# A change to a kernel

A Trainium2 kernel in raw Bass. Each change is traced through the code before it is run; then its result is given, and at the end why.

## The inputs

From the reference program:

~~~python
D_MODEL = 2048
BATCH = 1
SEQ = 128
DEPTH = 1
DEC_BATCH = 1
DEC_SEQ = 256
PAST_LEN = 128
GRID_W = 64
HEAD_DIM = 128
H_A = 6
KV_A = 2
H_B = 6
KV_B = 2
WINDOW = 128
H_C = 4
NOPE_DIM = 128
ROPE_DIM = 64
V_DIM = 128
KV_RANK = 256
MIX_WIDTH = H_A * HEAD_DIM + H_B * HEAD_DIM + H_C * V_DIM
N_GROUPS = 4
EXPERTS_PER_GROUP = 8
N_EXPERTS = N_GROUPS * EXPERTS_PER_GROUP
TOP_K = 2
D_EXPERT = 512
Q_BLOCK = 128
MOE_BLOCK = 128
RMS_EPS = 1e-6
ROPE_THETA = 10000.0
NEG_INF = -1e30
PROJ_SIZES = (H_A * HEAD_DIM, KV_A * HEAD_DIM, KV_A * HEAD_DIM,
              H_B * HEAD_DIM, KV_B * HEAD_DIM, KV_B * HEAD_DIM,
              H_C * (NOPE_DIM + ROPE_DIM), KV_RANK, ROPE_DIM)
PROJ_WIDTH = sum(PROJ_SIZES)
PROJ_SPLITS = tuple(sum(PROJ_SIZES[:i + 1]) for i in range(len(PROJ_SIZES) - 1))
kernel_name = "hybrid_diffusion_prefix_trunk_step"
~~~

The reference program's inputs, by name, type and shape:

~~~text
x_prompt: float32 [1, 128, 2048]
x_sample: float32 [1, 256, 2048]
cache_a_k: float32 [1, 1, 128, 2, 128]
cache_a_v: float32 [1, 1, 128, 2, 128]
cache_b_k: float32 [1, 1, 128, 2, 128]
cache_b_v: float32 [1, 1, 128, 2, 128]
cache_c_kv: float32 [1, 1, 128, 256]
cache_c_krope: float32 [1, 1, 128, 64]
c: float32 [1, 2048]
c_ctx: float32 [2048]
g_attn: float32 [1, 2048]
g_ffn: float32 [1, 2048]
w_mod: float32 [1, 2048, 12288]
b_mod: float32 [1, 12288]
w_in: float32 [1, 2048, 3648]
a_qn: float32 [1, 128]
a_kn: float32 [1, 128]
b_qn: float32 [1, 128]
b_kn: float32 [1, 128]
b_sink: float32 [1, 6]
c_kvn: float32 [1, 256]
w_ukv: float32 [1, 256, 1024]
c_qn: float32 [1, 192]
c_kn: float32 [1, 192]
w_o: float32 [1, 2048, 2048]
w_rg: float32 [1, 2048, 4]
b_rg: float32 [1, 4]
w_re: float32 [1, 2048, 32]
b_re: float32 [1, 32]
w1: float32 [1, 32, 2048, 512]
w3: float32 [1, 32, 2048, 512]
w2: float32 [1, 32, 512, 2048]
~~~

## The kernel

This version passes the check below. Parts that the changes do not touch are left out, as marked.

~~~python
from contextlib import ExitStack
import concourse.bass as bass
import numpy as np
from concourse import mybir
F32 = mybir.dt.float32
I32 = mybir.dt.int32
BF16 = mybir.dt.bfloat16
ACT = mybir.ActivationFunctionType
ALU = mybir.AluOpType
AX = mybir.AxisListType.X
P = 128
D = 2048
TILES = 3
T = TILES * P
KD = D // P
# ... lines 16 to 26 left out
TOP_K = 2
FF = 512
CAP = 64
MAX_Q = T // CAP
MAX_PAIRS = (EXPERTS + (T * TOP_K - EXPERTS) // CAP + 1) // 2
PAIRS = MAX_PAIRS + 1
ITEMS = 2 * PAIRS
ASSIGN = TOP_K * TILES
# ... lines 35 to 40 left out
BACKS = 4 * TILES
# ... lines 42 to 49 left out
SH1, SC1, G1, SH2, SC2, G2 = range(6)
FIRST_GROUPS = (SC1, SH1)
OUT_ORDER = [(0, 0), (0, 1), (0, 2), (1, 0), (1, 1), (1, 2), (2, 0), (2, 1), (3, 0), (3, 1), (2, 2), (3, 2)]
LATER_GROUPS = (G1, SH2, SC2, G2)
def const_layout():
    at, out = 0, {}
    for name, n in (("ident", P), ("ones", P), ("tri_b", P // 2), ("ones_b", P // 2), ("mask", 2 * P), ("cos", 2 * 64), ("sin", 2 * 64),
# ... lines 57 to 63 stand in the diff
    return out, at
def constants():
    lay, n = const_layout()
    c = np.zeros((P, n + T), np.float32)
    def put(name, v):
        at, w = lay[name]
        c[:, at:at + w] = np.asarray(v, np.float32).reshape(-1, w)
    p = np.arange(P)
    put("ident", np.eye(P))
    put("ones", np.ones((P, P)))
    def put_b(name, v):
        at, w = lay[name]
        top = np.ascontiguousarray(np.asarray(v, np.float32).reshape(P, 2 * w)).view(np.uint32) >> 16
# ... lines 77 to 84 stand in the diff
    for dim, cn, sn in ((HD, "cos", "sin"), (ROPE, "cosr", "sinr")):
        axis = dim // 2
        inv = np.float32(THETA) ** (-np.arange(0, axis, 2, dtype=np.float32) / np.float32(axis))
        row, col = (tok // GRID_W).astype(np.float32), (tok % GRID_W).astype(np.float32)
        ang = np.concatenate([row[:, None] * inv, col[:, None] * inv], 1).astype(np.float32)
        for name, v in ((cn, np.cos(ang)), (sn, np.sin(ang))):
            put(name, v.reshape(2, P, axis).transpose(1, 0, 2).reshape(P, -1))
    put("tokens", np.arange(T)[None])
    put("items", np.arange(ITEMS)[None])
    put("slots", (p % CAP + 1)[None])
    put("rev32", EXPERTS - np.arange(EXPERTS)[None])
    put("rev4", GROUPS - np.arange(GROUPS)[None])
    put("experts", np.arange(EXPERTS)[None])
    t = np.arange(TILES)[None] * P + p[:, None]
    put("tok", np.repeat(t, TOP_K, 1) - MISSING)
    put("pow", -0.5 * np.ones((P, 4)))
    put("caps", CAP * np.arange(1, MAX_Q)[None])
    put("fold", p[:, None] % 32 == np.arange(3)[None])
    put("pick_sh", (p[:, None] == 0) & (np.arange(3)[None] < 2))
    put("pick_sc", ((p[:, None] == 32) & (np.arange(3)[None] < 2)) | ((p[:, None] == 64) & (np.arange(3)[None] == 2)))
    return c
def plan():
# ... lines 107 to 114 left out
    later = [(g, k) for g in LATER_GROUPS for k in range(KD)]
# ... lines 116 to 199 left out
    for cc in range(4):
# ... lines 201 to 211 left out
def build(nc, ins, outs):
# ... lines 213 to 222 left out
    for s in steps:
# ... lines 224 to 230 left out
        if s[0] == "qk":
            turn_before[s[1]] = last_turn
    early = [jobs.index((name, t)) for name in EARLY for t in range(TILES)]
    in_turn = [n for n in range(n_jobs) if n not in early]
    acc_no = {n: r for r, n in enumerate(in_turn)}
    n_turn = len(in_turn)
    first_b = [u for u, at in enumerate(atts) if at[0] == "B"][0]
    def attention_of(u):
        g, h, t = atts[u]
        keys = slice(0, P) if t == 0 else slice(P, 4 * P)
        tiles = [0] if t == 0 else [1, 2, 3]
        return g, h, t, keys, tiles
    with ExitStack() as ctx:
        def sb(name, shape, dt=F32):
            return ctx.enter_context(nc.sbuf_tensor(name, shape, dt))
        def sem(name):
            return ctx.enter_context(nc.semaphore(name))
        ring = sb("ring", [P, SLOTS, D])
        r1 = sb("r1", [P, TILES * D])
        r2 = sb("r2", [P, TILES * D])
# ... lines 251 to 253 left out
        csil = sb("csil", [P, KD, 3])
        cvec = sb("cvec", [P, 2, KD])
        mod_row = sb("mod_row", [P, 512])
        gain_row = sb("gain_row", [P, 512])
        mod_t = sb("mod_t", [P, 2, KD, 2])
        cols_t = mod_t[:].rearrange("p a k c -> p (a k c)").rearrange("p (a c k) -> p a c k", a=2, c=2)
# ... lines 260 to 262 left out
        gat_now = sb("gat_now", [P, 1], I32)
        w_now = sb("w_now", [P, 1])
        def K(name):
# ... lines 266 to 272 stand in the diff
        qo = r2[:].rearrange("p (t h q) -> p t h q", t=TILES, h=HEADS)
        h2 = xn
        at3 = [0]
        def r3_at(at, *shape):
            n = int(np.prod(shape))
# ... lines 278 to 281 left out
        def r3_next(*shape):
            v = r3_at(at3[0], *shape)
            at3[0] += int(np.prod(shape))
# ... lines 285 to 304 left out
        zero_oh = r3_at(6 * D + 72, (ASSIGN + 1) * EXPERTS // 2).bitcast(BF16).rearrange("p (a e) -> p a e", a=ASSIGN + 1)
# ... lines 306 to 308 left out
        xg, xg_t = r3_at(4096, D), r3_at(6144, KD, P)
# ... lines 310 to 314 left out
        row_tab = r3_next(PAIRS).bitcast(I32)
# ... lines 316 to 318 left out
        oh_tmp = r3_next(ASSIGN, EXPERTS)
        more, more_in, more_ex, zero32 = (r3_next(EXPERTS) for _ in range(4))
        at_item = r3_next(ASSIGN, ITEMS)
        at_slot = r3_next(ASSIGN, P)
        vals = r3_next(ASSIGN, 2, ITEMS)
        over = r3_next(ITEMS - EXPERTS, EXPERTS)
        beyond = r3_next(EXPERTS, MAX_Q - 1)
        eid = r3_next(ITEMS)
        asg = r3_next(12, ASSIGN)
        odd = r3_next(HALF_PAIR)
        n_extra = r3_next(1)
        g_s = r3_next(TILES, GROUPS)
        assert at3[0] <= 8192 + 3072
        ats = [lay["mask"][0]]
        def cst_next(*shape):
            n = int(np.prod(shape))
            v = cst[:, ats[0]:ats[0] + n]
            ats[0] += n
            names = "abcd"[:len(shape)]
            return v.rearrange(f"p ({' '.join(names)}) -> p {' '.join(names)}", **dict(zip(names[:-1], shape[:-1])))
        lg = cst_next(TILES, GROUPS + EXPERTS)
# ... lines 340 to 347 stand in the diff
            v = gains[:, off[0]:off[0] + n]
            off[0] += n
# ... lines 350 to 354 left out
        w_r = gains[:, 0:2 * KD * 36].rearrange("p (c k n) -> p c k n", c=2, k=KD)
# ... lines 356 to 360 left out
        def sm(n):
            v = small[:, s_at[0]:s_at[0] + n]
            s_at[0] += n
            return v
        ss, rstd = ([sm(4) for _ in range(3)] for _ in range(2))
        kr_ss = sm(4)
        mx, nmx, rsum, rinv, esink = ([sm(1), sm(1)] for _ in range(5))
# ... lines 368 to 374 stand in the diff
        n_acc = n_turn + 4 * TILES
        early_bank = (bank[0], bank[1], bank[2], bank[3], bank[6], bank[7])
        xn_banks = (bank[3], bank[6], bank[7], bank[0], bank[1], bank[2])
        first_ps = (bank[4], bank[5])
# ... lines 379 to 385 left out
                return z_ready, in_turn[r - 3] + 1
            return x1_ready, r - 2 - n_turn
# ... lines 388 to 394 stand in the diff
        h2_d = nc.dram_tensor("h2_d", [T, D], F32).ap()
        slot_full = [sem(f"slot_full{i}") for i in range(SLOTS)]
        slot_free = [sem(f"slot_free{i}") for i in range(SLOTS)]
        big_full = [sem(f"big_full{i}") for i in range(BIG)]
        big_free = [sem(f"big_free{i}") for i in range(BIG)]
        cond_in, const_in, gains_in = sem("cond_in"), sem("const_in"), sem("gains_in")
        x_in = [sem(f"x_in{t}") for t in range(TILES)]
        rows_clear, first_rows_in, first_full, first_copied = (sem(n) for n in (
            "rows_clear", "first_rows_in", "first_full", "first_copied"))
        xn_turned, xn_read_a, xn_read_v, early_full = (sem(n) for n in ("xn_turned", "xn_read_a", "xn_read_v", "early_full"))
        cache_k_in, cache_v_in = sem("cache_k_in"), sem("cache_v_in")
        cleared, csil_ready = sem("cleared"), sem("csil_ready")
        row_in, mod_done, mod_read, row_scaled, row_out = (sem(n) for n in (
            "row_in", "mod_done", "mod_read", "row_scaled", "row_out"))
        modt_full, modt_ready = sem("modt_full"), sem("modt_ready")
        ssx_ready, rx_ready, xn_ready = sem("ssx_ready"), sem("rx_ready"), sem("xn_ready")
        tp_full, tp_read = sem("tp_full"), sem("tp_read")
        h_ready = sem("h_ready")
        acc_full = sem("acc_full")
        z_ready, rstd_ready, norm_ready, turned = (sem(n) for n in ("z_ready", "rstd_ready", "norm_ready", "turned"))
        krg_ready, krss_ready = sem("krg_ready"), sem("krss_ready")
        state_out = sem("state_out")
        s_full, nmax_ready, e_ready, p_ready, o_full, o_ready = (sem(n) for n in (
            "s_full", "nmax_ready", "e_ready", "p_ready", "o_full", "o_ready"))
        g1_in, sh2_in, a2_in, xres_in, wr_in = (sem(n) for n in ("g1_in", "sh2_in", "a2_in", "xres_in", "wr_in"))
        x1_ready, ss2_ready, ss2s_ready, r2_ready, h2_ready, h2_out = (sem(n) for n in (
            "x1_ready", "ss2_ready", "ss2s_ready", "r2_ready", "h2_ready", "h2_out"))
        cols_full, cols_read, lg_part = sem("cols_full"), sem("cols_read"), sem("lg_part")
# ... lines 423 to 430 stand in the diff
        oh_ready, rank_full, vals_ready, tab_full, tab_ready = (sem(n) for n in (
            "oh_ready", "rank_full", "vals_ready", "tab_full", "tab_ready"))
        gidx, xg_in, xt_full, xt_read_a, xt_read_v = (sem(n) for n in (
            "gidx", "xg_in", "xt_full", "xt_read_a", "xt_read_v"))
        xg_clear, w_ready = sem("xg_clear"), sem("w_ready")
        h1_full, h3_full, sg_ready, act_ready, at_full, at_read_a, at_read_v = (sem(n) for n in (
            "h1_full", "h3_full", "sg_ready", "act_ready", "at_full", "at_read_a", "at_read_v"))
        y_full, y_read_a, y_read_v = sem("y_full"), sem("y_read_a"), sem("y_read_v")
        tokens_in, y_split, back_full, back_read = (sem(n) for n in ("tokens_in", "y_split", "back_full", "back_read"))
        y_upper, y_rest, y_middle = sem("y_upper"), sem("y_rest"), sem("y_middle")
        g2_in, final_out = sem("g2_in"), sem("final_out")
        v_step, p_step = sem("v_step"), sem("p_step")
        block = ctx.enter_context(nc.Block())
        def rows_in(n):
            return 32 * (n + 1 + (n >= LATER_GROUPS.index(SC2)))
        def unit_source(u, e=0):
            kind = u[0]
            if kind == "mod":
                _, g, k = u
                return (ins["w_mod"][0].rearrange("(p j) n -> p j n", j=KD)[:, k, g * D:(g + 1) * D], (D,))
            if kind == "first":
                _, g, i, m = u
                at = g * D + 512 * i
                return ins["w_mod"][0].rearrange("(p j) n -> p j n", j=KD)[:, 4 * m:4 * m + 4, at:at + 512], (4, 512)
# ... lines 455 to 460 left out
            if kind == "out":
                _, cc, i = u
                return (ins["w_o"][0].rearrange("(j p) n -> p j n", p=P)[:, 4 * i:4 * i + 4, cc * 512:(cc + 1) * 512],
                        (4, 512))
            if kind == "moe0":
                _, n = u
                if n < 16:
                    w = ins["w1" if n < 8 else "w3"][0][n % 2]
                    return w.rearrange("(p j) n -> p j n", j=KD)[:, 4 * (n % 8 // 2):4 * (n % 8 // 2) + 4, :], (4, 512)
# ... lines 470 to 550 left out
        def small_free(u):
            slots = (2 * slot_of(u), 2 * slot_of(u) + 1)
            return [frees[max(m for m in frees if m % SLOTS == slot)] for slot in slots]
        def moe_free(u, m):
            if u in moe_done:
                full, n = moe_done[u]
                return full, m * n + 2 * n
# ... lines 558 to 562 left out
        def _(sp):
            for m, u in enumerate(units):
                slot = m % SLOTS
                if m >= SLOTS:
                    sp.wait_ge(*frees[m - SLOTS])
                src, shape = unit_source(u)
                sp.dma_start(cut(slot, shape), src).then_inc(slot_full[slot], 16)
            for u in range(FIRST_UNITS):
# ... lines 571 to 574 left out
                if u in first_no:
                    sp.wait_ge(*frees[first_no[u] - SLOTS])
                    sp.dma_start(dst, src).then_inc(slot_full[first_no[u] % SLOTS], 16)
                else:
                    if u == EXTRA[0]:
# ... lines 580 to 585 stand in the diff
            e = [sp.value_load(expert_of[0:1, 2 + c:3 + c], min_val=0, max_val=EXPERTS - 1) for c in range(2)]
            for u in range(MOE_UNITS):
                if u < BIG:
                    for free in small_free(u):
                        sp.wait_ge(*free)
                else:
                    sp.wait_ge(*moe_free(u - BIG, 0))
                src, shape = unit_source(("moe", u), e[u % 2])
                sp.dma_start(big_cut(slot_of(u), shape), src).then_inc(big_full[slot_of(u)], 16)
            with sp.Fori(0, n) as m:
                e = [sp.value_load(expert_of[0:1, bass.ds(2 * m + 4 + c, 1)], min_val=0, max_val=EXPERTS - 1)
                     for c in range(2)]
                for u in range(MOE_UNITS):
                    sp.wait_ge(*(moe_free(u + BIG, m) if u < BIG else moe_free(u - BIG, m + 1)))
                    src, shape = unit_source(("moe", u), e[u % 2])
                    sp.dma_start(big_cut(slot_of(u), shape), src).then_inc(big_full[slot_of(u)], 16)
            for k in range(BACKS):
                c, t = k // TILES, k % TILES
                sp.wait_ge(back_read, n * BACKS + BACKS + k + 1)
                cols = slice(c * 512, c * 512 + 512)
                dst = outs["y_prompt"][0] if t == 0 else outs["y_sample"][0, (t - 1) * P:t * P, :]
                sp.dma_start(dst[:, cols], x1[:, t, cols]).then_inc(final_out, 16)
            sp.wait_ge(final_out, 16 * BACKS)
        @block.tensor
        def _(pe):
            def arrived(m):
                pe.wait_ge(slot_full[m % SLOTS], (m // SLOTS + 1) * 16)
            def first_unit(i, c, m):
# ... lines 614 to 616 left out
                if m == 0:
                    if i:
                        pe.wait_ge(modt_ready, 2 * i + c - 1)
                    pe.matmul(ps[0:3, :], K("pick_sh" if c else "pick_sc"), first_rows[:, 512 * i:512 * i + 512],
# ... lines 621 to 680 left out
            def mod_step(g, k):
# ... lines 682 to 689 left out
                mm.then_inc(*((slot_free[m % SLOTS], 1) if k < KD - 1 else (mod_done, 1)))
# ... lines 691 to 701 left out
            def turn_cols(n):
                cc, t = OUT_ORDER[n]
# ... lines 704 to 708 left out
                for i in range(4):
                    mm = pe.transpose(cols_ps[:, i * P:(i + 1) * P], x1[:, t, cc * 512 + i:(cc + 1) * 512:4], ident)
                mm.then_inc(cols_full, 1)
            def logits(n):
                cc, t = OUT_ORDER[n]
# ... lines 714 to 718 left out
                for i in range(4):
                    mm = pe.matmul(lg_ps[t][:, 0:36], x1_cols[n % 2][:, i * P:(i + 1) * P],
                                   w_r[:, min(t, 1), 4 * cc + i, :], start=(cc == 0 and i == 0), stop=(cc == 3 and i == 3))
                mm.then_inc(lg_part, 1)
            def shift_row():
                pe.wait_ge(wr_in, 8 * 16)
                pe.wait_ge(cols_in, 4 * 16)
                for c in range(2):
                    for k in range(KD):
                        mm = pe.matmul(rank_ps[32 * c:32 * c + 1, 256:292], cols_t[:, 1, c, k:k + 1], w_r[:, 0, k, :],
                                       start=(k == 0), stop=(k == KD - 1))
                mm.then_inc(brow_full, 1)
            def spread_row():
                pe.wait_ge(brow_ready, 1)
                for c in range(2):
                    mm = pe.matmul((rank_ps, lg_ps[2])[c][:, 300:336], ones[32 * c:32 * c + 1, :],
                                   bias2[32 * c:32 * c + 1, c, :], start=True, stop=True)
                mm.then_inc(bias_full, 1)
            def tile_rank(t, part):
                a0, cols = 2 * t, slice(64 * t, 64 * t + 64)
                if part == 0:
                    for c in range(a0):
                        mm = pe.matmul(rank_ps[:, cols].rearrange("p (a e) -> p a e", a=2), ones_b,
                                       oh[:, c, :].unsqueeze(1).to_broadcast([P, 2, EXPERTS]), start=(c == 0), stop=False)
                    return mm
                pe.wait_ge(oh_ready, t + 1)
                pe.matmul(rank_ps[:, cols].rearrange("p (a e) -> p a e", a=2), ones_b, zero_oh[:, 0:a0 + 2:a0 + 1, :],
# ... lines 746 to 756 stand in the diff
                if s[0] == "mod":
                    mod_step(s[1], s[2])
                elif s[0] == "proj" and s[1] not in early:
# ... lines 760 to 762 left out
                    for i in range(4):
# ... lines 764 to 766 left out
                        for j in range(4):
                            k = 4 * i + j
                            mm = pe.matmul(acc[a % 3][:, 0:w], h_t[:, k, t * P:(t + 1) * P], wu[:, j, :],
                                           start=(k == 0), stop=(k == KD - 1))
                        if i == 3:
                            mm.then_inc(acc_full, 1)
                        elif t == TILES - 1:
# ... lines 774 to 840 left out
                elif s[0] == "pv":
# ... lines 842 to 847 left out
                    for i, tt in enumerate(tiles):
# ... lines 849 to 852 left out
                elif s[0] == "out":
                    _, cc, t = s
                    acc_wait(a)
                    if cc == 0 and t == 0:
                        pe.wait_ge(o_ready, n_atts)
                    no = OUT_ORDER.index((cc, t))
                    for i in range(4):
                        m = unit_no[("out", cc, i)]
                        arrived(m)
                        wu = cut(m % SLOTS, (4, 512))
                        for j in range(4):
                            k = 4 * i + j
                            mm = pe.matmul(acc[a % 3][:, :], qo[:, t, k, :], wu[:, j, :],
                                           start=(k == 0), stop=(k == KD - 1))
                        if i == 3:
                            mm.then_inc(acc_full, 1)
                        elif t == TILES - 1:
# ... lines 870 to 880 left out
            tile_rank(0, 1)
            tile_rank(1, 0)
# ... lines 883 to 894 stand in the diff
            def turn_x(half):
                for b in range(2):
                    for i in range(4):
                        j = 8 * half + 4 * b + i
                        mm = pe.transpose(xt_ps[2 * half + b][:, i * P:(i + 1) * P], xg[:, j::KD], ident)
                mm.then_inc(xt_full, 1)
            def back(i, k):
                c, t = k // TILES, k % TILES
# ... lines 903 to 915 left out
            def first_arrived(u):
                if u in first_no:
                    arrived(first_no[u])
# ... lines 919 to 925 stand in the diff
                turn_x(1)
            def turn_act(m):
                pe.wait_ge(act_ready, m + 2)
                for q in range(4):
                    mm = pe.transpose((h1_ps, h3_ps)[q // 2][:, q % 2 * P:(q % 2 + 1) * P], act[:, q::4], ident)
# ... lines 931 to 940 stand in the diff
                        pe.wait_ge(*((xt_read_a, j // 8 + 1) if j % 8 == 0 else (xt_read_v, j // 8 + 1)))
                    for c in range(2):
# ... lines 943 to 945 left out
                    for c in range(2):
                        u = 8 * w + j // 4 * 2 + c
                        mm = pe.matmul(ps[64 * c:64 * c + 64, :], xg_t[:, j, 64 * c:64 * c + 64],
                                       first_place(u)[:, j % 4 * 512:j % 4 * 512 + 512], start=(j == 0), stop=(j == KD - 1))
# ... lines 950 to 958 left out
                if w == 0:
                    pe.wait_ge(vals_ready, 1)
                    for c in range(ASSIGN):
                        mm = pe.matmul(tab_ps[:, 0:2 * ITEMS], at_slot[:, c, :], vals[:, c, :, :].rearrange("p v i -> p (v i)"),
                                       start=(c == 0), stop=(c == ASSIGN - 1))
                    mm.then_inc(tab_full, 1)
            turn_next(-1, backs=False)
            turn_act(-1)
            pe.wait_ge(tab_ready, 1)
            for f in range(4):
# ... lines 969 to 971 left out
                for c in range(4):
                    if f == 0 and c == 2:
                        pe.wait_ge(xt_read_a, 4)
                        pe.wait_ge(xt_read_v, 4)
                    for h, u in enumerate((ua, ub)):
# ... lines 977 to 983 left out
            with pe.Fori(0, n) as m:
                pe.wait_ge(xt_read_a, m * 2 + 4)
                pe.wait_ge(xt_read_v, m * 2 + 4)
# ... lines 987 to 1001 left out
                for f in range(4):
# ... lines 1003 to 1006 left out
                    for c in range(4):
                        if f == 0 and c == 2:
                            pe.wait_ge(xt_read_a, m * 2 + 6)
                            pe.wait_ge(xt_read_v, m * 2 + 6)
# ... lines 1011 to 1021 left out
        def _(act_e):
            e = act_e
            e.dma_start(cvec[:, 0, :], ins["c_ctx"].rearrange("(p k) -> p k", k=KD)).then_inc(cond_in, 16)
            e.dma_start(cvec[:, 1, :], ins["c"][0].rearrange("(p k) -> p k", k=KD)).then_inc(cond_in, 16)
# ... lines 1026 to 1037 left out
            for g in range(0, 12, 2):
                t, b = g // 4, g % 4
                e.wait_ge(xn_turned, g + 1)
                e.activation(h_t[:, 4 * b:4 * b + 4, t * P:(t + 1) * P],
                             xn_banks[g % 6][:, :].rearrange("p (k x) -> p k x", k=4), ACT.Copy).then_inc(xn_read_a, 1)
            def cols_out(n):
                e.wait_ge(cols_full, n + 1)
                e.wait_ge(ss2_ready, n + 1)
                e.activation(x1_cols[n % 2][:, :], cols_ps[:, :], ACT.Copy).then_inc(cols_read, 1)
            states = 0
            for s in steps:
# ... lines 1049 to 1137 left out
                elif s[0] == "qk":
# ... lines 1139 to 1149 left out
                elif s[0] == "pt":
# ... lines 1151 to 1156 left out
                    e.activation(prob_t[u % 2][:, 0:len(tiles), :].rearrange("p a b -> p (a b)"),
                                 tp[no % 2][:, 0:len(tiles) * P], ACT.Copy).then_inc(tp_read, 1)
                elif s[0] == "out":
                    _, cc, t = s
                    n = OUT_ORDER.index((cc, t))
# ... lines 1162 to 1164 left out
                    elif n == 0:
                        e.wait_ge(row_out, 4 * 32)
                    e.activation(x1_cols[n % 2][:, :], x1[:, t, cc * 512:(cc + 1) * 512], ACT.Square,
                                 accum_out=ss2[:, 4 * t + cc:4 * t + cc + 1]).then_inc(ss2_ready, 1)
                    cols_out(n)
            def x_out(n, half):
                e.wait_ge(xt_full, n)
                e.activation(xg_t[:, 8 * half:8 * half + 4, :].rearrange("p a b -> p (a b)"), xt_ps[2 * half][:, :],
                             ACT.Copy).then_inc(xt_read_a, 1)
            def front(m):
# ... lines 1175 to 1184 stand in the diff
                e.wait_ge(y_full, 4 * m + c + 5)
                if c == 0:
                    e.wait_ge(w_ready, m + 2)
                e.activation(y_sb[:, 0, :], y_ps[c][:, :], ACT.Copy, scale=w_now[:, 0:1])
                e.activation(y_part[:, 0, c, :], y_ps[c][:, :], ACT.Copy, scale=w_now[:, 0:1]).then_inc(y_read_a, 1)
                e.wait_ge(y_read_v, 2 * m + c // 2 + 3)
                e.activation(y_part[:, 0, c + 1, :], y_sb[:, 1, :], ACT.Copy).then_inc(y_upper, 1)
# ... lines 1192 to 1199 stand in the diff
            e.activation(r_, d_, ACT.Exp).then_inc(re_out, 1)
            front(-1)
# ... lines 1202 to 1210 left out
        def _(v):
            own = [0]
            def after(ins):
                own[0] += 1
                ins.then_inc(v_step, 1)
                v.wait_ge(v_step, own[0])
# ... lines 1217 to 1291 left out
            def residual(n):
                cc, t = OUT_ORDER[n]
# ... lines 1294 to 1301 left out
            def scaled_residual(n):
                cc, t = OUT_ORDER[n]
# ... lines 1304 to 1307 left out
                v.tensor_tensor(x1a[t][:, cols], x1[:, t, cols], a2b[:, cond, cols], ALU.mult).then_inc(xa_ready, 1)
# ... lines 1309 to 1318 left out
            def spread_bias():
                v.wait_ge(bias_full, 1)
                for c in range(2):
                    v.tensor_copy(bias2[:, c, :], (rank_ps, lg_ps[2])[c][:, 300:336]).then_inc(bias_ready, 1)
            def normalised(t):
# ... lines 1324 to 1326 left out
                v.wait_ge(xa_ready, (9, 10, 12)[t])
                v.scalar_tensor_tensor(out=h2[:, t, :], in0=x1a[t], scalar=r2s[:, t:t + 1], in1=sh2b[:, min(t, 1), :],
                                       op0=ALU.mult, op1=ALU.add).then_inc(h2_ready, 1)
            def choose(t):
# ... lines 1331 to 1334 left out
                row, col = lg[:, t, :], slice(t, t + 1)
# ... lines 1336 to 1340 left out
                after(v.scalar_tensor_tensor(out=g_ev[:, t, :], in0=gl, scalar=gmax[:, col], in1=K("rev4"),
                                             op0=ALU.is_equal, op1=ALU.mult))
                after(v.tensor_reduce(gvm[:, col], g_ev[:, t, :], AX, ALU.max))
                after(v.tensor_scalar(g_pen[:, t, :], g_ev[:, t, :], gvm[:, col], NEG, ALU.is_lt, ALU.mult))
                after(v.tensor_tensor(sel.rearrange("p (g e) -> p g e", g=GROUPS), el,
                                      g_pen[:, t, :].unsqueeze(2).to_broadcast([P, GROUPS, PER_GROUP]), ALU.add))
                for k in range(TOP_K):
                    m_, vm = (m0, m1)[k][:, col], (vm0, vm1)[k][:, col]
                    after(v.tensor_reduce(m_, sel, AX, ALU.max))
                    after(v.scalar_tensor_tensor(out=e_ev, in0=sel, scalar=m_, in1=K("rev32"), op0=ALU.is_equal, op1=ALU.mult))
                    after(v.tensor_reduce(vm, e_ev, AX, ALU.max))
                    last = v.tensor_scalar(oh[:, 2 * t + k, :], e_ev, vm, None, ALU.is_equal)
# ... lines 1353 to 1355 left out
                                                     op0=ALU.mult, op1=ALU.add))
                last.then_inc(oh_ready, 1)
# ... lines 1358 to 1369 stand in the diff
                    n = LATER_GROUPS.index(g)
                    v.wait_ge(mod_done, n + 1)
                    v.wait_ge(row_in, rows_in(n))
                    v.tensor_tensor(mod_row[:], mod_ps[:, :], mod_row[:], ALU.add).then_inc(mod_read, 1)
                    if g == SC2:
# ... lines 1375 to 1453 left out
                elif s[0] == "out":
                    _, cc, t = s
                    n = OUT_ORDER.index((cc, t))
# ... lines 1457 to 1470 left out
                    elif n == 10:
                        choose(1)
# ... lines 1473 to 1482 stand in the diff
            after(v.tensor_tensor(oh_tmp, oh, rank_ps[:, 0:192].rearrange("p (a e) -> p a e", a=ASSIGN), ALU.mult))
            after(v.tensor_reduce(rank, oh_tmp, AX, ALU.add))
            def caps(n):
                return K("caps").unsqueeze(1).to_broadcast([P, n, MAX_Q - 1])
            v.tensor_tensor(beyond, rank_ps[:, 192:224].unsqueeze(2).to_broadcast([P, EXPERTS, MAX_Q - 1]), caps(EXPERTS),
                            ALU.is_gt).then_inc(rank_taken, 1)
            v.memset(zero32, 0.0)
            after(v.tensor_tensor(oh_tmp, oh, K("experts").unsqueeze(1).to_broadcast([P, ASSIGN, EXPERTS]), ALU.mult))
# ... lines 1491 to 1494 left out
            after(v.tensor_tensor(oh_tmp, oh, more_ex.unsqueeze(1).to_broadcast([P, ASSIGN, EXPERTS]), ALU.mult))
            after(v.tensor_reduce(ovb, oh_tmp, AX, ALU.add))
            after(v.tensor_tensor(beyond[:, 0:ASSIGN, :], rank.unsqueeze(2).to_broadcast([P, ASSIGN, MAX_Q - 1]),
                                  caps(ASSIGN), ALU.is_ge))
            after(v.tensor_reduce(q_, beyond[:, 0:ASSIGN, :], AX, ALU.add))
            after(v.scalar_tensor_tensor(out=slot_a, in0=q_, scalar=-float(CAP), in1=rank, op0=ALU.mult, op1=ALU.add))
            v.tensor_scalar(slot_a, slot_a, 1.0, None, ALU.add)
            after(v.tensor_tensor(tmp6, ovb, q_, ALU.add))
            after(v.scalar_tensor_tensor(out=tmp6, in0=tmp6, scalar=float(EXPERTS - 1), in1=exp_a,
# ... lines 1504 to 1506 left out
            def b6(x, n):
                return x.unsqueeze(2).to_broadcast([P, ASSIGN, n])
            v.tensor_tensor(at_slot, K("slots").unsqueeze(1).to_broadcast([P, ASSIGN, P]), b6(slot_a, P), ALU.is_equal)
            after(v.tensor_tensor(at_item, K("items").unsqueeze(1).to_broadcast([P, ASSIGN, ITEMS]),
                                  b6(item_a, ITEMS), ALU.is_equal))
            v.tensor_tensor(vals[:, :, 0, :], at_item, b6(K("tok"), ITEMS), ALU.mult)
            def x_out(n, half):
                v.wait_ge(xt_full, n)
                v.tensor_copy(xg_t[:, 8 * half + 4:8 * half + 8, :].rearrange("p a b -> p (a b)"),
                              xt_ps[2 * half + 1][:, :]).then_inc(xt_read_v, 1)
# ... lines 1517 to 1524 stand in the diff
            after(v.reciprocal(gp, gsum))
            v.wait_ge(re_out, 1)
# ... lines 1527 to 1532 left out
            v.tensor_copy(eid[0:1, 0:EXPERTS], K("experts")[0:1, :])
            after(v.tensor_scalar(eid[0:1, EXPERTS:], K("items")[0:1, 0:n_over], 0.0, None, ALU.add))
            after(v.tensor_tensor(over[0:1], more_in[0:1].unsqueeze(1).to_broadcast([1, n_over, EXPERTS]),
                                  eid[0:1, EXPERTS:].unsqueeze(2).to_broadcast([1, n_over, EXPERTS]), ALU.is_le))
            after(v.tensor_reduce(eid[0:1, EXPERTS:], over[0:1], AX, ALU.add))
            after(v.tensor_scalar(eid[0:1, EXPERTS:], eid[0:1, EXPERTS:], float(EXPERTS - 1), None, ALU.min))
            v.tensor_copy(expert_of[:], eid[0:1, :])
            after(v.tensor_scalar(odd[0:1], K("items")[0:1, 0:EXPERTS:2], more_in[0:1, EXPERTS - 1:EXPERTS], None, ALU.is_lt))
            after(v.tensor_reduce(n_extra[0:1], odd[0:1], AX, ALU.add))
            v.tensor_scalar(n_items[:, 0:1], n_extra[0:1], float(HALF_PAIR - 1), None, ALU.add)
            v.tensor_scalar(n_items[:, 1:2], n_extra[0:1], float(HALF_PAIR - 2), None, ALU.add)
            v.wait_ge(tab_full, 1)
            for h in range(2):
                r = slice(64 * h, 64 * h + 64)
                v.tensor_scalar(row_f[r], tab_ps[r, h:ITEMS:2], MISSING, None, ALU.add)
                v.tensor_scalar(tok_tab[r], tab_ps[r, h:ITEMS:2], MISSING, None, ALU.add)
                last = v.tensor_copy(w_tab[r], tab_ps[r, ITEMS + h:2 * ITEMS:2])
            after(last)
            v.tensor_copy(row_tab, row_f).then_inc(tab_ready, 1)
            def back(i, k):
                v.wait_ge(back_full, i * BACKS + k + 1)
                c, t = k // TILES, k % TILES
                cols = slice(c * 512, (c + 1) * 512)
                v.tensor_tensor(y_ps[k % 4][:, :], y_ps[k % 4][:, :], g2b[:, min(t, 1), cols], ALU.mult).then_inc(strip_scaled, 1)
                v.wait_ge(strip_scaled, i * BACKS + k + 1)
                return v.tensor_tensor(x1[:, t, cols], x1[:, t, cols], y_ps[k % 4][:, :], ALU.add)
            def front(m):
# ... lines 1560 to 1569 stand in the diff
                    v.wait_ge(y_split, 4 * m + c + 4)
                if c == 0:
                    v.wait_ge(w_ready, m + 2)
# ... lines 1573 to 1585 left out
            v.tensor_scalar(of_token, tokens, tok_tab[:, 0:1], None, ALU.is_equal)
# ... lines 1587 to 1590 left out
            with v.Fori(0, n) as m:
# ... lines 1592 to 1595 left out
                v.tensor_scalar(of_token, tokens, tok_tab[:, bass.ds(m + 1, 1)], None, ALU.is_equal)
# ... lines 1597 to 1601 left out
        def _(g_):
            g = g_
            own = [0]
            def after(ins):
                own[0] += 1
                ins.then_inc(p_step, 1)
                g.wait_ge(p_step, own[0])
# ... lines 1609 to 1615 left out
            def store_row(g_):
# ... lines 1617 to 1620 left out
                for c in range(2):
                    g.dma_start(mod_d[g_, c].rearrange("(q n) -> q n", q=4), mod_row[c:P:32, :]).then_inc(row_out, 16)
# ... lines 1623 to 1630 left out
            for t in range(TILES):
# ... lines 1632 to 1645 left out
            for s in steps:
                if s[0] == "mod" and s[2] == KD - 1 and s[1] >= G1:
                    store_row(s[1])
                elif s[0] == "mod" and s[2] == 3 and s[1] > G1:
                    g.wait_ge(row_out, 32 * (s[1] - G1))
# ... lines 1651 to 1665 left out
                elif s == ("qk", first_b):
                    g.wait_ge(norm_ready, n_jobs)
                    for at, w, name in ((0, GROUPS, "w_rg"), (GROUPS, EXPERTS, "w_re")):
# ... lines 1669 to 1674 stand in the diff
                        g.dma_start(v_ab[k.upper()][:, 1, :, :], ins[f"cache_{k}_v"][0, 0]).then_inc(cache_v_in, 16)
                elif s[0] == "out":
                    _, cc, t = s
                    if (cc, t) == (0, 0):
                        g.wait_ge(acc_full, n_turn)
                        g.dma_start(x1[:, 0, :], ins["x_prompt"][0]).then_inc(xres_in, 16)
                        g.dma_start(x1[:, 1:3, :], ins["x_sample"][0].rearrange("(t p) d -> p t d", p=P)).then_inc(xres_in, 16)
                        g.wait_ge(o_ready, n_atts)
                        g.wait_ge(state_out, 6 * 16)
# ... lines 1684 to 1693 stand in the diff
                        after(g.tensor_tensor(q, ss2[:, 4 * t:4 * t + 1], ss2[:, 4 * t + 1:4 * t + 2], ALU.add))
                        after(g.tensor_tensor(q, q, ss2[:, 4 * t + 2:4 * t + 3], ALU.add))
                        after(g.tensor_scalar(q, q, 1.0 / D, EPS, ALU.mult, ALU.add))
                    if cc == 3:
                        g.wait_ge(ss2_ready, OUT_ORDER.index((cc, t)) + 1)
                        after(g.tensor_scalar(ss2s[:, t:t + 1], ss2[:, 4 * t + 3:4 * t + 4], 1.0 / D, ss2q[:, t:t + 1], ALU.mult, ALU.add))
                        power(r2s[:, t:t + 1], ss2s[:, t:t + 1], 1).then_inc(r2_ready, 1)
                        g.wait_ge(h2_ready, t + 1)
                        g.dma_start(h2_d[t * P:(t + 1) * P, :], h2[:, t, :]).then_inc(h2_out, 16)
                        if t == 0:
                            g.memset(xg, 0.0).then_inc(xg_clear, 1)
            gather_bound = g.to_reg(T - 1)
            def gather():
# ... lines 1707 to 1734 stand in the diff
    from concourse.bass_utils import run_bass_kernel_spmd as run
    nc = bacc.Bacc("TRN2", target_bir_lowering=False, num_devices=1)
    arrays = {f"in_{n}": np.ascontiguousarray(inputs[n]) for n in IN_NAMES}
# ... lines 1738 to 1744 left out
~~~

## The check

Each version is built for the chip and then run in the instruction-level simulator with its race detector on. The run must end, and the outputs must be finite and agree with the reference within bounds. A version can fail by a data race, a semaphore race, a deadlock, NaN or inf, wrong values, a read of memory that it has not written, or a refusal by the build. The simulator fills memory that was never written with NaN and refuses most reads of bytes that still belong to an earlier tile.

## Change 1, to the kernel above

~~~diff
--- before.py
+++ after.py
@@ -57,7 +57,7 @@
                     ("cosr", 2 * 32), ("sinr", 2 * 32), ("items", ITEMS), ("slots", P),
                     ("rev32", EXPERTS), ("rev4", GROUPS), ("experts", EXPERTS), ("tok", ASSIGN),
                     ("pow", 4), ("fold", 3), ("pick_sc", 3), ("pick_sh", 3),
-                    ("caps", MAX_Q - 1), ("row_b", 4)):
+                    ("caps", MAX_Q - 1)):
         out[name] = (at, n)
         at += n
     out["tokens"] = (at, T)
@@ -77,8 +77,6 @@
         c[:, at:at + w] = np.ascontiguousarray(top.astype(np.uint16)).view(np.float32)
     put_b("tri_b", p[:, None] < p[None, :])
     put_b("ones_b", np.ones((P, P)))
-    put_b("row_b", np.concatenate([np.stack([np.full(P, t - 32), p], 1) for t in range(TILES)] +
-                                  [np.tile([[32, 0]], (P, 1))], 1))
     put("mask", np.concatenate([np.where(p[None, :] <= p[:, None], 0.0, NEG),
                                 np.where(p[:, None] <= p[None, :], 0.0, NEG)], 1))
     tok = np.arange(2 * P)
@@ -266,7 +264,6 @@
             at, w = lay[name]
             return cst[:, at:at + w]
         ident, ones, tri_b, ones_b = K("ident"), K("ones"), K("tri_b").bitcast(BF16), K("ones_b").bitcast(BF16)
-        row_b = K("row_b").bitcast(BF16).rearrange("p (t x) -> p t x", t=TILES + 1)
         h_t = r1[:].rearrange("p (k t) -> p k t", k=KD)
         x1 = r1[:].rearrange("p (t d) -> p t d", t=TILES)
         xn = r2[:].rearrange("p (t d) -> p t d", t=TILES)
@@ -340,8 +337,8 @@
         g_ev, g_pen = cst_next(TILES, GROUPS), cst_next(TILES, GROUPS)
         sel, e_ev = cst_next(EXPERTS), cst_next(EXPERTS)
         gmax, gvm, m0, m1, vm0, vm1, gsum, gp, d_, r_, den, rden = (cst_next(TILES) for _ in range(12))
-        first_rank = cst_next(ASSIGN, 2)
-        at_first = cst_next(ASSIGN * P // 2).bitcast(BF16).rearrange("p (a h s) -> p a h s", a=ASSIGN, h=2)
+        first_rank, first_slot = cst_next(ASSIGN, 2), cst_next(TILES, 2)
+        at_first = cst_next(TILES, 2, CAP)
         assert ats[0] <= lay["items"][0]
         off = [0]
         def gain(n):
@@ -368,7 +365,6 @@
         ssx, rx = sm(4), sm(4)
         ss2 = sm(12)
         ss2q, ss2s, r2s = sm(4), sm(4), sm(4)
-        first_token = sm(2)
         first_gain = sm(KD)
         bank = [ctx.enter_context(nc.psum_tensor(f"bank{i}", [P, 512], F32)) for i in range(8)]
         acc, mod_ps, tp, sc_ps = bank[0:3], bank[3], bank[4:6], bank[6:8]
@@ -388,7 +384,7 @@
         def acc_done(n):
             return (early_full, early.index(n) + 1) if n in early else (acc_full, acc_no[n] + 1)
         tab_ps, cols_ps, lg_ps, rank_ps = bank[3], bank[4], (bank[6], bank[3], bank[5]), bank[7]
-        first_ps0 = tab_ps[:, 0:2]
+        pick_ps = (bank[2], bank[3], bank[4], bank[6])
         h1_ps, h3_ps, y_ps = bank[0], bank[1], bank[2:6]
         xt_ps = (bank[6], bank[7], bank[4], bank[5])
         mod_d = nc.dram_tensor("mod_d", [6, 2, D], F32).ap()
@@ -423,8 +419,8 @@
         lg_taken = sem("lg_taken")
         cols_in, brow_full, brow_ready, bias_full, bias_ready, wr_scaled = (sem(n) for n in (
             "cols_in", "brow_full", "brow_ready", "bias_full", "bias_ready", "wr_scaled"))
-        xa_ready, ss2q_ready, ge_done, first_at, first_row_full, gat_ready, rank_taken = (sem(n) for n in (
-            "xa_ready", "ss2q_ready", "ge_done", "first_at", "first_row_full", "gat_ready", "rank_taken"))
+        xa_ready, ss2q_ready, ge_done, first_at, pick_full, rank_taken = (sem(n) for n in (
+            "xa_ready", "ss2q_ready", "ge_done", "first_at", "pick_full", "rank_taken"))
         extra_full = [sem(f"extra_full{i}") for i in range(EXTRA[1] - EXTRA[0])]
         extra_free, strip_scaled = sem("extra_free"), sem("strip_scaled")
         ge_in, ge_out, re_in, re_out = sem("ge_in"), sem("ge_out"), sem("re_in"), sem("re_out")
@@ -580,6 +576,7 @@
                         sp.wait_ge(h2_ready, TILES)
                     elif u == EXTRA[0] + 2:
                         sp.wait_ge(h2_out, TILES * 16)
+                        sp.wait_ge(pick_full, 4)
                     sp.dma_start(dst, src).then_inc(extra_full[u - EXTRA[0]], 16)
             sp.wait_ge(tab_ready, 1)
             n = sp.value_load(n_items[0:1, 1:2], min_val=HALF_PAIR - 2, max_val=MAX_PAIRS - 2)
@@ -746,11 +743,12 @@
                           start=(t == 0), stop=False)
                 return pe.matmul(rank_ps[:, cols], tri_b, oh[:, a0:a0 + 2, :].rearrange("p a e -> p (a e)"),
                                  start=False, stop=True)
-            def first_rows_of(t):
-                pe.wait_ge(first_at, t + 1)
-                for c in (2 * t, 2 * t + 1):
-                    mm = pe.matmul(first_ps0, at_first[:, c, :, :].rearrange("p h s -> p (h s)"), row_b[:, t, :],
-                                   start=False, stop=(c == ASSIGN - 1))
+            def pick(t, b):
+                for i in range(4):
+                    j = 4 * b + i
+                    mm = pe.matmul(pick_ps[b][:, i * P:(i + 1) * P], h2[:, t, j::KD],
+                                   at_first[:, t, :, :].rearrange("p h s -> p (h s)"),
+                                   start=(t == 0 and i == 0), stop=(t == TILES - 1 and i == 3))
                 return mm
             a = 0
             for s in steps:
@@ -883,12 +881,17 @@
             tile_rank(1, 1)
             tile_rank(2, 0).then_inc(rank_full, 1)
             turn_cols(last_no)
-            pe.matmul(first_ps0, ones_b[0:1, :], row_b[0:1, TILES, :], start=True, stop=False)
-            first_rows_of(0)
-            first_rows_of(1)
             logits(last_no)
+            for t in range(TILES - 1):
+                pe.wait_ge(h2_ready, t + 1)
+                pe.wait_ge(first_at, t + 1)
+                for b in range(4):
+                    pick(t, b)
             tile_rank(2, 1).then_inc(rank_full, 1)
-            first_rows_of(2).then_inc(first_row_full, 1)
+            pe.wait_ge(h2_ready, TILES)
+            pe.wait_ge(first_at, TILES)
+            for b in range(4):
+                pick(TILES - 1, b).then_inc(pick_full, 1)
             for c in range(ASSIGN):
                 mm = pe.matmul(rank_ps[:, 192:224], ones_b, oh[:, c, :], start=(c == 0), stop=(c == ASSIGN - 1))
             mm.then_inc(rank_full, 1)
@@ -919,7 +922,9 @@
                 else:
                     pe.wait_ge(extra_full[u - EXTRA[0]], 16)
             def turn_next(m, backs=True):
-                pe.wait_ge(xg_in, m * 16 + 48)
+                pe.wait_ge(xg_in, m * 16 + 32)
+                if not backs:
+                    pe.wait_ge(rank_taken, 1)
                 turn_x(0)
                 if backs:
                     pe.wait_ge(back_read, m * BACKS + BACKS)
@@ -931,10 +936,6 @@
                 mm.then_inc(at_full, 1)
                 pe.wait_ge(at_read_a, m + 2)
                 pe.wait_ge(at_read_v, m + 2)
-            pe.wait_ge(rank_taken, 1)
-            pe.wait_ge(xg_in, 16)
-            turn_x(0)
-            turn_x(1)
             for w, ps in enumerate((h1_ps, h3_ps)):
                 for j in range(KD):
                     if w == 0 and j in (0, 4, 8, 12):
@@ -1175,10 +1176,10 @@
                 e.wait_ge(h1_full, m + 2)
                 e.activation(act, h1_ps[:, :], ACT.Silu).then_inc(sg_ready, 1)
                 e.wait_ge(h3_full, m + 2)
-                x_out(2 * m + 5, 0)
+                x_out(2 * m + 3, 0)
                 e.wait_ge(at_full, m + 2)
                 e.activation(act_t[:, 0:2, :].rearrange("p a b -> p (a b)"), h1_ps[:, 0:256], ACT.Copy).then_inc(at_read_a, 1)
-                x_out(2 * m + 6, 1)
+                x_out(2 * m + 4, 1)
             def parts(m, c, split):
                 if split:
                     e.wait_ge(y_split, 4 * m + c + 3)
@@ -1192,8 +1193,10 @@
                 for h in range(2):
                     e.wait_ge(y_rest, 4 * m + c + h + 5)
                     e.activation(y_part[:, 1, c + h, :], y_sb[:, h, :], ACT.Copy).then_inc(y_middle, 1)
-            x_out(1, 0)
-            x_out(2, 1)
+            for b in (0, 2):
+                e.wait_ge(pick_full, b + 1)
+                e.activation(xg_t[:, 4 * b:4 * b + 4, :].rearrange("p a b -> p (a b)"), pick_ps[b][:, :],
+                             ACT.Copy).then_inc(xt_read_a, 1)
             e.wait_ge(ge_in, 1)
             e.activation(g_s, g_s, ACT.Exp).then_inc(ge_out, 1)
             e.wait_ge(re_in, 1)
@@ -1358,12 +1361,13 @@
             def first_slots(t):
                 v.wait_ge(rank_full, 1 + t // 2)
                 v.wait_ge(oh_ready, t + 1)
-                own_rank, two = first_rank[:, 2 * t:2 * t + 2, :], slice(2 * t, 2 * t + 2)
-                after(v.scalar_tensor_tensor(out=own_rank, in0=rank_ps[:, 64 * t:64 * t + 64].rearrange("p (a e) -> p a e", a=2)[:, :, 0:2],
+                two = slice(2 * t, 2 * t + 2)
+                after(v.scalar_tensor_tensor(out=first_rank[:, two, :],
+                                             in0=rank_ps[:, 64 * t:64 * t + 64].rearrange("p (a e) -> p a e", a=2)[:, :, 0:2],
                                              scalar=1.0, in1=oh[:, two, 0:2], op0=ALU.add, op1=ALU.mult))
-                v.tensor_tensor(at_first[:, two, :, :],
-                                K("slots").rearrange("p (h s) -> p h s", h=2).unsqueeze(1).to_broadcast([P, 2, 2, CAP]),
-                                own_rank.unsqueeze(3).to_broadcast([P, 2, 2, CAP]), ALU.is_equal).then_inc(first_at, 1)
+                after(v.tensor_tensor(first_slot[:, t, :], first_rank[:, 2 * t, :], first_rank[:, 2 * t + 1, :], ALU.add))
+                v.tensor_tensor(at_first[:, t, :, :], K("slots").rearrange("p (h s) -> p h s", h=2),
+                                first_slot[:, t, :].unsqueeze(2).to_broadcast([P, 2, CAP]), ALU.is_equal).then_inc(first_at, 1)
             for s in steps:
                 if s[0] == "mod" and s[2] == KD - 1:
                     g = s[1]
@@ -1473,10 +1477,9 @@
             normalised(2)
             choose(2)
             first_slots(2)
-            v.wait_ge(first_row_full, 1)
-            after(v.tensor_copy(first_token[:, :], first_ps0))
-            v.scalar_tensor_tensor(out=gat_now[:], in0=first_token[:, 0:1], scalar=float(P), in1=first_token[:, 1:2],
-                                   op0=ALU.mult, op1=ALU.add).then_inc(gat_ready, 1)
+            for b in (1, 3):
+                v.wait_ge(pick_full, b + 1)
+                v.tensor_copy(xg_t[:, 4 * b:4 * b + 4, :].rearrange("p a b -> p (a b)"), pick_ps[b][:, :]).then_inc(xt_read_v, 1)
             rank, exp_a, ovb, q_, slot_a, item_a, tmp6 = (asg[:, i, :] for i in range(1, 8))
             weight = asg[:, 0, :]
             v.wait_ge(rank_full, 3)
@@ -1517,8 +1520,6 @@
             v.tensor_tensor(g_s, lg[:, :, 0:GROUPS], gmax.unsqueeze(2).to_broadcast([P, TILES, GROUPS]),
                             ALU.subtract).then_inc(ge_in, 1)
             v.tensor_tensor(d_, m1, m0, ALU.subtract).then_inc(re_in, 1)
-            x_out(1, 0)
-            x_out(2, 1)
             pair_weight = weight.rearrange("p (t k) -> p t k", k=TOP_K)
             v.wait_ge(ge_out, 1)
             after(v.tensor_reduce(gsum, g_s, AX, ALU.add))
@@ -1560,10 +1561,10 @@
                 v.wait_ge(h3_full, m + 2)
                 v.wait_ge(sg_ready, m + 2)
                 v.tensor_tensor(act, act, h3_ps[:, :], ALU.mult).then_inc(act_ready, 1)
-                x_out(2 * m + 5, 0)
+                x_out(2 * m + 3, 0)
                 v.wait_ge(at_full, m + 2)
                 v.tensor_copy(act_t[:, 2:4, :].rearrange("p a b -> p (a b)"), h3_ps[:, 0:256]).then_inc(at_read_v, 1)
-                x_out(2 * m + 6, 1)
+                x_out(2 * m + 4, 1)
             def parts(m, c, split):
                 v.wait_ge(y_full, 4 * m + c + 6)
                 if split:
@@ -1669,6 +1670,12 @@
                         for cc in range(4):
                             g.dma_start(w_r[:, 0, 4 * cc:4 * cc + 4, at:at + w],
                                         ins[name][0].rearrange("(cc p i) n -> cc p i n", cc=4, i=4)[cc]).then_inc(wr_in, 16)
+                elif s == ("qk", first_b + 6):
+                    g.wait_ge(row_out, 3 * 32)
+                    for x, n in enumerate((SC2, SH2)):
+                        for c in range(2):
+                            g.dma_start(cols_t[:, x, c, :].rearrange("p (cc i) -> p cc i", cc=4),
+                                        mod_d[n, c].rearrange("(cc p i) -> p cc i", cc=4, i=4)).then_inc(cols_in, 16)
                 elif s == ("cache", "a"):
                     g.wait_ge(o_full, 12)
                     for k in "ab":
@@ -1684,10 +1691,6 @@
                         for dst, n, done in ((g1b, G1, g1_in), (a2b, SC2, a2_in), (sh2b, SH2, sh2_in)):
                             for c in range(2):
                                 g.dma_start(dst[:, c, :], mod_d[n, c].partition_broadcast(P)).then_inc(done, 16)
-                        for x, n in enumerate((SC2, SH2)):
-                            for c in range(2):
-                                g.dma_start(cols_t[:, x, c, :].rearrange("p (cc i) -> p cc i", cc=4),
-                                            mod_d[n, c].rearrange("(cc p i) -> p cc i", cc=4, i=4)).then_inc(cols_in, 16)
                     if (cc, t) in ((2, 0), (2, 1), (2, 2)):
                         g.wait_ge(ss2_ready, OUT_ORDER.index((cc, t)) + 1)
                         q = ss2q[:, t:t + 1]
@@ -1707,28 +1710,23 @@
                 g.indirect_dma_start(out=xg, out_offset=None, in_=h2_d,
                                      in_offset=bass.IndirectOffsetOnAxis(ap=gat_now[:], axis=0),
                                      bounds_check=gather_bound, oob_is_err=False).then_inc(xg_in, 16)
-            g.wait_ge(h2_out, TILES * 16)
-            g.wait_ge(gat_ready, 1)
-            g.wait_ge(xg_clear, 1)
-            gather()
             g.dma_start(tokens, ins["consts"][:, n_const:n_const + T]).then_inc(tokens_in, 16)
             g.wait_ge(row_out, 4 * 32)
             g.wait_ge(extra_free, 2)
             for c in range(2):
                 g.dma_start(g2b[:, c, :], mod_d[G2, c].partition_broadcast(P)).then_inc(g2_in, 16)
-            g.wait_ge(xt_full, 2)
-            g.wait_ge(xg_in, 16)
+            g.wait_ge(h2_out, TILES * 16)
+            g.wait_ge(xg_clear, 1)
             g.wait_ge(tab_ready, 1)
-            g.tensor_copy(gat_now[:], row_tab[:, 1:2]).then_inc(gidx, 16)
-            g.wait_ge(gidx, 16)
+            after(g.tensor_copy(gat_now[:], row_tab[:, 1:2]))
             gather()
             n = g.value_load(n_items[0:1, 0:1], min_val=HALF_PAIR - 1, max_val=MAX_PAIRS - 1)
             with g.Fori(0, n) as m:
-                g.wait_ge(xt_full, m * 2 + 4)
-                g.wait_ge(xg_in, m * 16 + 32)
+                g.wait_ge(xt_full, m * 2 + 2)
+                g.wait_ge(xg_in, m * 16 + 16)
                 g.tensor_copy(gat_now[:], row_tab[:, bass.ds(m + 2, 1)]).then_inc(gidx, 16)
                 g.wait_ge(tab_ready, 1)
-                g.wait_ge(gidx, m * 16 + 32)
+                g.wait_ge(gidx, m * 16 + 16)
                 gather()
 def kernel(**inputs):
     import concourse.bacc as bacc
~~~

### Trace

1. Hunks in order.
- Constants: `row_b` (4 columns) goes from the layout, the data and the view.
- Scratch: `first_slot` [3,2] is new and `at_first` becomes fp32 [3,2,64]; `first_token` goes.
- PSUM: `pick_ps` = banks 2, 3, 4, 6 replaces `first_ps0` (bank 3).
- Semaphores: `pick_full` replaces `first_row_full` and `gat_ready`.
- SP: one more wait before unit `EXTRA[0] + 2`.
- PE: `pick` replaces `first_rows_of`; `logits(last_no)` moves up; the initial `turn_x` pair goes; `turn_next` counts change.
- ACT and DVE: two copies each from `pick_ps` to `xg_t`; `x_out` numbers drop by 2; `first_slots` adds a sum.
- Pool: `cols_in` loads move to `("qk", first_b + 6)`; the first gather goes; the `tokens` load moves ahead of the waits; loop counts drop.

2. Space under `assert ats[0] <= lay["items"][0]`. From mask to items there are 256+128+128+64+64 = 640 columns. Taken: lg 108, g_ev and g_pen 24, sel and e_ev 64, twelve statistics 36, first_rank 12, first_slot 6, at_first 384. The sum is 634, so the assert holds. `row_b` was last in the layout before tokens, so no other offset moves, and `tokens` is read from DRAM at the recomputed `n_const`.

3. Is the one-hot right? `first_rank` = (rank+1)·oh for experts 0 and 1, shapes [P,2,2] throughout. `first_slot[:, t, :]` adds the two assignments. `choose` gives a token two different experts, so at most one term per expert is nonzero. Zero matches no slot, since slots run 1..64; a rank of 64 or more gives at least 65 and no match. Each dependent step stands in `after`, so the DVE read-after-write hazard is covered.

4. Does `pick` give the layout of the old transpose? Stationary `h2[:, t, j::KD]` is [128 tokens, 128 features d = 16p+j]; moving is [128 tokens, 128 slots]. The output is [p, slot] at column block i with j = 4b+i. The removed path produced `xg[:, j::KD]` transposed, the same [p, slot]. Copies put b=0,2 (ACT) and b=1,3 (DVE) at `xg_t[:, 4b:4b+4]`. Both operands are fp32, 512 columns fill one bank, and an empty slot becomes 0.

5. Accumulation bits. In each bank, t=0, i=0 has `start`, clearing the bank; i=1..3 find clear bits and overwrite; t=1 and t=2 add. Between t=1 and t=2 only `tile_rank(2,1)` runs on PE, in bank 7. The PSUM page's rule about one clear per bank is met.

6. Are the four banks free at `pick(0, b)`?
- Bank 2: acc of a%3. The count of turn jobs is in left-out lines, but one of the outs n=9 to 11 lands on bank 2. `turn_cols(last_no)` transposes x1 after residual(11); its wait is among left-out lines, but it must cover that x1 strip.
- Bank 3: lg_ps[1], read in choose(1). `tile_rank(1, 1)` waits `oh_ready` 2, later than that read.
- Bank 6: lg_ps[0], covered by `oh_ready` 1.
- Bank 4: cols_ps. `logits(last_no)` consumes the copied x1_cols, so it follows that copy, its wait being left out as well.
Moving logits before the picks is what makes bank 4 safe.

7. Later users of the same banks. Bank 3 is rewritten for tab_ps after `vals_ready`, which DVE raises after its b=1 copy. Bank 6 is rewritten in `turn_next(-1)` after `rank_taken`, also later on DVE than b=3. Bank 4 follows the j=8 wait on `xt_read_a` 2, ACT's b=2 copy. Bank 2 is y_ps, after the j=0 wait on ACT's b=0. Bank 7 takes the moved `rank_taken` wait. Bank 5, lg_ps[2], was read in choose(2), before `first_at` 3.

8. Does PE wait on something that needs PE? It waits `first_at` 2 before `tile_rank(2, 1)`; first_slots(1) needs `rank_full` 1, issued by `tile_rank(2, 0)`. It waits `first_at` 3 after `tile_rank(2,1)`, whose increment makes `rank_full` 2 for first_slots(2). choose(2) needs logits(11), already issued. normalised(2) needs xa_ready 12 and r2_ready, fed by DVE, ACT and Pool. No cycle shows. The `first_at` 2 wait also still keeps PE out of bank 7 during first_slots(1).

9. h2 lifetime. Picks read all three tiles. SP guards the unit after `h2_out` with `pick_full` 4, and every pick precedes PE's use of that unit. `EXTRA[0]` and +1 wait only for `h2_ready`; in the version before, the h2_out read of h2 was equally outstanding there, so those two units must lie outside h2 for that store to be safe.

10. xg_t is written earlier now. It is at r3 6144..8192, probably an aliased broadcast row; the exact aliases are in left-out lines. PE waited `h2_ready` 3 before the last picks, and normalised(2) follows `xa_ready` 12, so residual work with those rows has finished.

11. Counts. Pool: one gather before the loop, xg_in 16. PE `turn_next(-1)` waits 16 and makes xt_full 2; front(-1) waits 1 and 2. Loop m=0: Pool waits xt_full 2, xg_in 16, gidx 16, then gathers column 2; PE waits 32. At m=3: xt_full 8, xg_in 64, then PE 80; all follow. xt_read_a and xt_read_v: 2 from picks plus 2 from front(-1) give the 4 that the loop waits. The first gather index is now ordered by `after`. xg was zeroed, and `xg_clear` is still waited.

12. Pool's `cols_in` loads wait `row_out` 96, that is G1, SH2, SC2. The G2 store comes only after its own wait of 96, so no mixed increments meet it. If the step came before store_row(SC2) in plan, Pool would hang; the order is in left-out lines. The destination aliases mod_t, whose first-phase use precedes `norm_ready` n_jobs, already waited at `("qk", first_b)`.

13. The `tokens` load no longer follows `gat_ready`. Its place is left out. Pool has passed `h2_ready` 3, which covers row buffers but not w_r or x1_cols, still read by logits(11). Nothing printed places tokens there.

14. Weighing: the printed counts, banks and layout all close. The riskiest access is the pick into bank 4 and its neighbours, closed by `logits(last_no)` standing before the picks and by `oh_ready` 2. Remaining doubt lies in steps 12 and 13. The forecast is a pass.

Verdict before the run: it passes the check (chance of passing: 77 in 100).

### Result

The version passed the check.

## Why change 1 passed

A near version failed with a data race:

~~~text
RaceCondition: Single-core race (core 0)
WRITE(r2) without proper synchronization with prior op READ(r2) which is PE instruction #1639, but this WRITE is only synchronized with PE instructions through #1630. The current op is SDMA packets on HWDGE queue of SP (qSPDynamicHW) engines 0,1,2,3,4,5,6,7,8,9,10,11,12,13,14,15 (#163 on engine 0).
Prior Instruction I-3024 :  PE Matmult wait:S[first_at]>=1 out=[dt.float32@bank2_set:[[512, 128], [1, 128]]] in=[dt.float32@cst_set+634:[[1290, 128], [1, 128]], dt.float32@r2_set:[[6144, 128], [16, 128]]] start_tensor_calc=True stop_tensor_calc=False tile_size=(128, 128) tile_position=(0, 0) 
[cut]
~~~

From that version to this one:

~~~diff
--- before.py
+++ after.py
@@ -577,4 +577,5 @@
                     elif u == EXTRA[0] + 2:
                         sp.wait_ge(h2_out, TILES * 16)
+                        sp.wait_ge(pick_full, 4)
                     sp.dma_start(dst, src).then_inc(extra_full[u - EXTRA[0]], 16)
             sp.wait_ge(tab_ready, 1)
~~~

The easiest break was the lifetime of `h2`. Once `pick` reads `h2[:, t, j::KD]` on PE, the normalised rows have a reader other than the `h2_d` store. SP reuses `r2` for weights. `h2_ready` proves that DVE wrote the rows and `h2_out` that the store has read them; neither proves that PE has finished.

The passing version adds `sp.wait_ge(pick_full, 4)` before the load of unit `EXTRA[0] + 2`. The fourth increment sits on the last matmul of `pick(TILES - 1, 3)`. Matmuls complete in program order, as the Trainium skill's TensorE page states, so it covers every earlier pick. SP issues its loads in order, so later units stand behind the same wait.

The near version lacks only that line. Its message names the pair: the SP DMA's WRITE(r2) against PE instruction #1639, which waits `first_at` 1 and writes bank 2, so it belongs to `pick(0, 0)`. The DMA was ordered with PE only through #1630. That the DMA is the unit at `EXTRA[0] + 2` is likely; the message does not name the unit, but the added line cures it.

The deciding rule, that an overwrite must be ordered after the last read, comes from the message.

The trace in hindsight. The forecast was right. Step 9 decided it: `pick_full` 4 guards the unit after `h2_out`. Step 14 nevertheless ranked the bank 4 pick as riskiest, while the near run shows `r2` to be the place.

Step 2's 634 recounts as 250 + 384; the message's `cst_set+634` is 384 + 250, the start of `at_first`.

Steps 6, 9, 10, 12 and 13 rested in part on left-out lines: the accumulator count, the addresses of the first two `EXTRA` units, the aliases of `xg_t`, the place of the `cols_in` step in `plan`, and the place of `tokens`. The pass settles these doubts for the simulator; a chip run is not run.

To carry over. When a change gives a buffer a new reader on another engine, check that the DMA which later reuses those bytes stands behind a wait that proves that reader's last instruction complete, and the writer and the old reader too.
